# A change to a kernel

A Trainium2 kernel in raw Bass. Each change is traced through the code before it is run; then its result is given, and at the end why.

## The inputs

From the reference program:

~~~python
D_MODEL = 1024
BATCH = 1
SEQ = 256
DEPTH = 2
MEM_LEN = 256
NORM_EPS = 1e-6
SWA_Q_HEADS = 8
SWA_KV_HEADS = 2
SWA_HEAD_DIM = 64
SWA_WINDOW = 128
SWA_BLOCK = 128
ROPE_THETA = 150000.0
MOBA_HEADS = 8
MOBA_HEAD_DIM = 64
MOBA_BLOCK = 256
MOBA_TOPK = 3
MOBA_Q_CHUNK = 64
SSD_D_INNER = D_MODEL
SSD_HEAD_DIM = 64
SSD_HEADS = SSD_D_INNER // SSD_HEAD_DIM
SSD_GROUPS = 2
SSD_D_STATE = 128
SSD_CONV = 4
SSD_CHUNK = 128
DT_MIN = 0.001
DT_MAX = 0.1
X_HEADS = 4
X_HEAD_DIM = D_MODEL // X_HEADS
D_FF = 4 * D_MODEL
N_BRANCH = 3
SWA_Q_W = SWA_Q_HEADS * SWA_HEAD_DIM
SWA_KV_W = SWA_KV_HEADS * SWA_HEAD_DIM
MOBA_W = MOBA_HEADS * MOBA_HEAD_DIM
SSD_BC_W = SSD_GROUPS * SSD_D_STATE
SSD_XBC_W = SSD_D_INNER + 2 * SSD_BC_W
IN_SIZES = (SWA_Q_W, SWA_KV_W, SWA_KV_W, MOBA_W, MOBA_W, MOBA_W, SSD_D_INNER, SSD_XBC_W, SSD_HEADS)
D_IN_PROJ = sum(IN_SIZES)
kernel_name = 'hybrid_swa_moba_ssd_gated_block'
~~~

The reference program's inputs, by name, type and shape:

~~~text
x: float32 [1, 256, 1024]
mem: float32 [1, 256, 1024]
positions: int32 [1, 256]
norm_mix: float32 [2, 1024]
w_in: float32 [2, 1024, 4880]
w_gate: float32 [2, 1024, 3072]
b_gate: float32 [2, 3072]
swa_sinks: float32 [2, 8]
conv_w: float32 [2, 4, 1536]
conv_b: float32 [2, 1536]
dt_bias: float32 [2, 16]
a_log: float32 [2, 16]
d_skip: float32 [2, 16]
ssd_norm: float32 [2, 1024]
w_br_swa: float32 [2, 512, 1024]
w_br_moba: float32 [2, 512, 1024]
w_br_ssd: float32 [2, 1024, 1024]
w_mix_out: float32 [2, 1024, 1024]
norm_cross: float32 [2, 1024]
norm_mem: float32 [2, 1024]
w_cq: float32 [2, 1024, 1024]
w_ckv: float32 [2, 1024, 2048]
w_co: float32 [2, 1024, 1024]
norm_mlp: float32 [2, 1024]
w_up: float32 [2, 1024, 4096]
w_down: float32 [2, 4096, 1024]
final_norm: float32 [1024]
~~~

## The kernel

This version passes the check below. Parts that the changes do not touch are left out, as marked.

~~~python
import math
from contextlib import ExitStack
import numpy as np
import concourse.bass as bass
from concourse import mybir
F32 = mybir.dt.float32
F32R = mybir.dt.float32r
I32 = mybir.dt.int32
ALU = mybir.AluOpType
ACT = mybir.ActivationFunctionType
AX = mybir.AxisListType
P = 128
D = 1024
SEQ = 256
DEPTH = 2
KT = D // P
TT = SEQ // P
EPS = 1e-6
HD = 64
HEADS = 8
SWA_KV = 2
SSD_HEADS = 16
SSD_GROUPS = 2
ROPE_THETA = 150000.0
X_HEADS = 4
D_FF = 4 * D
FF_BLOCKS = D_FF // 512
NEG = -1.0e30
ATT_SCALE = HD ** -0.5
X_SCALE = (D // X_HEADS) ** -0.5
C_QA, C_KVA, C_QB, C_KB, C_VB, C_Z, C_XBC, C_DT = 0, 512, 768, 1280, 1792, 2304, 3328, 4864
PC_NORM = [0, 16, 8, 24]
PC_SSDN, PC_CONVW, PC_CONVB, PC_BGATE, PC_ROWS = 32, 40, 88, 100, 124
PC_DTB, PC_EXPA, PC_DSKIP, PC_SINK, PC_ALL = 124, 140, 156, 172, 180
RING = 3
def make_units():
    units = []
    def unit(kind, orient, weight, row, k_tiles, col, cols, act, index, part=0, first=True, last=True):
        units.append(dict(kind=kind, orient=orient, weight=weight, row=row, kt=k_tiles, col=col, cols=cols,
                          act=act, index=index, first=first, last=last, opens=len(units) - part))
    def stripe_b(kind, weight, col, cols, act, j, k_tiles=(4, 4)):
        for part, kt in enumerate(k_tiles):
            unit(kind, "B", weight, P * sum(k_tiles[:part]), kt, col, cols, act, j, part, part == 0,
                 part == len(k_tiles) - 1)
    def stripes_b(kind, weight, col, act, n):
        for j in range(n):
            stripe_b(kind, weight, col + 512 * j, 512, act, j)
    def stripes_a(kind, weight, col, act, n):
        for j in range(n):
            unit(kind, "A", weight, 0, 8, col + 256 * j, 256, act, j)
    def xbc(j):
        unit("xbc", "A", "w_in", 0, 8, C_XBC + 256 * j, 256, "h", j)
# ... lines 53 to 77 left out
    def up(f):
        for j in range(2):
            unit("up", "A", "w_up", 0, 8, 512 * f + 256 * j, 256, "hf", 2 * f + j)
    def down(f):
        for j in range(2):
            unit("down", "B", "w_down", 512 * f, 4, 512 * j, 512, "relu", 2 * f + j, 0,
                 f == 0, f == FF_BLOCKS - 1)
# ... lines 85 to 90 left out
UNITS = make_units()
NU = len(UNITS)
assert NU % RING == 0
def first_of(kind, index=0):
    return next(u for u, w in enumerate(UNITS) if w["kind"] == kind and w["index"] == index)
U_QA, U_KVA, U_VB = (first_of(k) for k in ("qa", "kva", "vb"))
U_XBC = [first_of("xbc", j) for j in range(6)]
U_Z = [first_of("z", j) for j in range(2)]
U_SWA = U_KVA + 2
U_GATE, U_BRA, U_BRB, U_BRC, U_MIX = (first_of(k) for k in ("gate", "branch_a", "branch_b", "branch_c", "mix"))
U_KX, U_QX, U_VX, U_CO, U_UP = (first_of(k) for k in ("kx", "qx", "vx", "co", "up"))
JOB_SLOT0 = U_SWA + 2
NJOBS = 24
SSD_JOB0, SSD_PAUSE = 16, 2
def job_slot(n):
    return JOB_SLOT0 + n + (SSD_PAUSE if n >= SSD_JOB0 else 0)
def job_at(s):
    return next((n for n in range(NJOBS) if job_slot(n) == s), -1)
SWA_T_SLOT = U_SWA + 1
DT_SLOT = U_VB + 1
ACS_SLOT, BTOK_SLOT, CB_SLOT, STATES_SLOT = U_XBC[3] + 2, U_XBC[4] + 3, U_XBC[5] + 4, U_XBC[5] + 6
XS_SLOTS = (U_Z[1] + 1, U_XBC[5] + 3)
MEM_SQUARE_SLOT, MEM_SCALE_SLOT = U_BRC + 1, U_BRC + 2
NORM_TURN_SLOT = {1: U_MIX, 2: U_QX - 2}
GROUPS = {U_QA: 2, U_CO + 2: 2, NU - 3: 3}
GROUP_ENDS = [u + n - 1 for u, n in GROUPS.items()]
GROUPED = [u + i for u, n in GROUPS.items() for i in range(n)]
CROSS_SLOT0 = U_QX + 1
def job_of(n):
    return n // 8, (n % 8) // 4, n % 4
S_HEAD = SEQ + 4
def head_of(j, i):
    return 2 * j + i
CLOSINGS = [(3, 0, 0, 0), (7, 0, 1, 0), (11, 1, 0, 0), (15, 1, 1, 0),
            (17, 2, 0, 0), (19, 2, 0, 1), (21, 2, 1, 0), (23, 2, 1, 1)]
CLOSE_SLOT = [job_slot(c[0]) + 2 for c in CLOSINGS]
ATTENTION_CLOSINGS, INNER_CLOSINGS, OUTER_CLOSINGS = (0, 1, 2, 3), (6, 7), (4, 5)
TURN_SLOT = [s + (2 if i in INNER_CLOSINGS else 1) for i, s in enumerate(CLOSE_SLOT)]
INNER_SLOTS = (ACS_SLOT, BTOK_SLOT, CB_SLOT) + XS_SLOTS + tuple(TURN_SLOT[i] for i in INNER_CLOSINGS)
assert len(set(INNER_SLOTS)) == len(INNER_SLOTS)
SB_, TB_, OB_, YB_ = 4, 5, 6, 7
def unit_banks(u, w):
    if w["kind"] == "down":
        return [("down", 2 * (w["index"] % 2) + t) for t in range(TT)]
    if w["orient"] == "B":
        return [(w["opens"], t) for t in range(TT)]
    if w["kind"] == "up":
        return [(u, m) for m in range(2)]
    return [(u, i) for i in range(w["cols"] // 256)]
def slot_banks(s):
    out = []
    if s == ACS_SLOT:
        out.append((YB_, ("acs",)))
    if s == CB_SLOT:
        out.append((YB_, ("cb",)))
    if s == BTOK_SLOT:
        out.append((YB_, ("btok",)))
    if s in XS_SLOTS:
        out += [(YB_, ("xs", XS_SLOTS.index(s), 0)), (SB_, ("xs", XS_SLOTS.index(s), 1))]
    for i in INNER_CLOSINGS:
        if s == TURN_SLOT[i]:
            out.append((YB_, ("closeT", i)))
    if s == SWA_T_SLOT:
        out += [(b, ("qkT", i)) for i, b in enumerate((SB_, TB_, OB_))]
    if 0 <= job_at(s) < SSD_JOB0:
        out += [(SB_, ("score", job_at(s), 0)), (TB_, ("score", job_at(s), 1))]
    if 0 <= job_at(s - 1) < SSD_JOB0:
        out.append((YB_, ("probsT", job_at(s - 1))))
    if job_at(s - 2) in [0, 4, 8, 12, 16, 18, 20, 22]:
        out.append((OB_, ("values", job_at(s - 2))))
    if s == STATES_SLOT:
        out += [(YB_, ("states", 0)), (SB_, ("states", 1))]
    for i, (_, branch, tile, group) in enumerate(CLOSINGS):
        if branch == 2 and tile == 1 and s == CLOSE_SLOT[i]:
            out.append((SB_, ("yoff", group)))
    for i in OUTER_CLOSINGS:
        if s == TURN_SLOT[i]:
            out.append((YB_, ("closeT", i)))
    for n in (1, 2):
        if s == NORM_TURN_SLOT[n]:
            out += [(SB_ + b, ("norm", n, b)) for b in range(4)]
# ... lines 172 to 185 left out
    def use(bank, key):
        where[key] = (bank, uses[bank])
        uses[bank] += 1
# ... lines 189 to 191 left out
        for key in unit_banks(u, w):
# ... lines 193 to 199 left out
        for bank, key in slot_banks(u):
            use(bank, key)
    return where, uses
BANK_OF, BANK_USES = make_banks()
class Signal:
    def __init__(self, sem, per_layer, credit=0):
        self.sem, self.per_layer, self.credit = sem, per_layer, credit
    def at(self, l, n):
        assert n + self.credit > 0
        return self.sem, l * self.per_layer + (n + self.credit)
class Steps:
    def __init__(self, eng, sem):
        self.eng, self.sem, self.n = eng, sem, 0
    def mark(self, ins):
        ins.then_inc(self.sem, 1)
        self.n += 1
    def settle(self):
        self.eng.wait_ge(self.sem, self.n)
    def link(self, ins):
        self.mark(ins)
        self.settle()
def trunk(nc, a, out):
    ctx = ExitStack()
    with ctx:
        top = [-(-nc.sbuf_base // 64) * 64]
        def at(name, shape, dtype, offset):
            return nc.alloc_sbuf_tensor_at(name, shape, dtype, offset=offset)
        def region(n_bytes):
            offset = top[0]
            top[0] += n_bytes
            assert top[0] <= nc.sbuf_usable_end, top[0]
            return offset
        def keep(name, shape, dtype=F32):
            size = int(np.prod(shape[1:])) * 4
            return at(name, shape, dtype, region(-(-size // 32) * 32))
# ... lines 235 to 278 left out
        s_sb = keep("s_sb", [P, 2, 2 * S_HEAD])
# ... lines 280 to 308 left out
        row_max = keep("row_max", [P, 2])
# ... lines 310 to 324 left out
        psum = ctx.enter_context(nc.psum_tensor("psum", [P, 8, 512], F32))
        def sem(name):
            return ctx.enter_context(nc.semaphore(name))
# ... lines 328 to 333 left out
        unit_done = Signal(sem("unit_done"), NU, RING)
        bank_full = [sem(f"bank_full{b}") for b in range(8)]
        bank_free = [sem(f"bank_free{b}") for b in range(8)]
        half_ready = sem("half_ready")
        hi_first = Signal(sem("hi_first"), 1)
        tile0_done = Signal(sem("tile0_done"), len(GROUPS))
        mem_scaled = Signal(sem("mem_scaled"), TT)
        sq_done = Signal(sem("sq_done"), 8)
        rstd_done = Signal(sem("rstd_done"), 5)
        htok_done = Signal(sem("htok_done"), TT)
        norm_hi = Signal(sem("norm_hi"), 16)
        roped = Signal(sem("roped"), 4)
        masked = Signal(sem("masked"), 16, 1)
        exp_done = Signal(sem("exp_done"), NJOBS)
        weighed = Signal(sem("weighed"), 8)
        values_done = Signal(sem("values_done"), NJOBS)
        rden_made, probs_scaled = Signal(sem("rden_made"), SSD_JOB0), Signal(sem("probs_scaled"), SSD_JOB0)
        conv_done = Signal(sem("conv_done"), 6)
        conv_tanh = Signal(sem("conv_tanh"), 6)
        xbc_ready = Signal(sem("xbc_ready"), 6)
        z_tanh = Signal(sem("z_tanh"), 4)
        sp_arg = Signal(sem("sp_arg"), 1)
        sp_exp = Signal(sem("sp_exp"), 1)
        adt_ready = Signal(sem("adt_ready"), 1)
        acs_turned = Signal(sem("acs_turned"), 1)
# ... lines 359 to 394 left out
        def norm_place(l, n, b):
            return 4 * n + ((0, 2, 1, 3)[b] if (l, n) == (0, 0) else b) + 1
        def bank(key):
            return psum[:, BANK_OF[key][0], :]
        def is_free(l, key):
            b, k = BANK_OF[key]
            return bank_free[b], l * BANK_USES[b] + (k + 1)
        def is_full(l, key):
            b, k = BANK_OF[key]
            return bank_full[b], l * FULLS[b] + (FULL_OF[key] + 1)
        def is_read(l, key):
            b, k = BANK_OF[key]
            return bank_free[b], l * BANK_USES[b] + (k + 2)
        def wait_lo(eng, l, u):
            if u % NU == 0:
                eng.wait_ge(*lo_first.at(l, 2))
            else:
                eng.wait_ge(*lo_ready.at(l, u))
        def x_left(eng, l, t):
            if l == 0:
                eng.wait_ge(x_loaded[t], 16)
                return
            for j in range(2):
                b, k = BANK_OF[("down", 2 * j + t)]
                assert k == BANK_USES[b] - 1
                eng.wait_ge(bank_free[b], l * BANK_USES[b] + 1)
        def wait_read(eng, l, keys):
            last = {}
            for key in keys:
                b, k = BANK_OF[key]
                if b not in last or k > BANK_OF[last[b]][1]:
                    last[b] = key
            for key in last.values():
                eng.wait_ge(*is_read(l, key))
        def free(key):
            return bank_free[BANK_OF[key][0]]
        def full(key):
            return bank_full[BANK_OF[key][0]]
        FULL_OF, FULLS = {}, [0] * 8
        for key, (b, k) in sorted(BANK_OF.items(), key=lambda kv: (kv[1][0], kv[1][1])):
            if isinstance(key[0], int) or key[0] in ("down", "values"):
                continue
            FULL_OF[key] = FULLS[b]
            FULLS[b] += 1
        weights = {n: a[n] for n in ("w_in", "w_gate", "w_br_swa", "w_br_moba", "w_br_ssd", "w_mix_out",
                                     "w_cq", "w_ckv", "w_co", "w_up", "w_down")}
        acs_rows = nc.dram_tensor("acs_rows", (DEPTH, TT, SSD_HEADS * P), F32, kind="Internal").ap()
        inv = nc.inline_tensor(
            (np.float32(ROPE_THETA) ** (-np.arange(HD // 2, dtype=np.float32) / np.float32(HD // 2)))
            .astype(np.float32)[None, :], "rope_inverse_frequencies")
        block = ctx.enter_context(nc.Block())
        def prev_user(u):
            return u - RING
        def unit_bank(u, i):
            return unit_banks(u, UNITS[u])[i]
        def wide(ap, n):
            return ap.unsqueeze(2).to_broadcast([P, ap.shape[1], n])
        @block.sync
        def _(sp):
            for l in range(DEPTH):
                for u, w in enumerate(UNITS):
# ... lines 456 to 464 left out
                    if n >= SSD_JOB0:
# ... lines 466 to 469 left out
                        else:
                            sp.wait_ge(*decays_made.at(l, n - 1 - SSD_JOB0))
                        _, t, j = job_of(n)
                        sp.dma_start(pT_sb[:, n % 2, :], acs_rows[l, t, 4 * j * P:4 * (j + 1) * P]
# ... lines 474 to 517 left out
        def _(pool):
            POOL_CONSTANTS = (1.0 / D, SSD_GROUPS / D, EPS, -0.5, X_SCALE ** -2 / D, X_SCALE ** -2 * EPS, -1.0)
            NORM_CONSTANTS = ((1.0 / D, EPS, 3), (1.0 / D, EPS, 3), (X_SCALE ** -2 / D, X_SCALE ** -2 * EPS, 3),
# ... lines 521 to 536 left out
            def select(ap, step, base, channel, op, fill):
                pool.affine_select(out=ap, in_=ap, pattern=[[step, P]], compare_op=op, fill=fill, base=base,
                                   channel_multiplier=channel).then_inc(const_made, 1)
# ... lines 540 to 544 left out
            def step(sem, value, ins):
                ins.then_inc(sem, 1)
                pool.wait_ge(sem, value)
            def norm(n, t0, t1, mean_made, made):
                mean, eps, power = NORM_CONSTANTS[n]
                ts = slice(t0, t1)
                step(*mean_made, pool.tensor_scalar(ms[:, n, ts], sq[:, n, ts], mean, eps, ALU.mult, ALU.add))
                pool.tensor_tensor(rstd[:, n, ts], ms[:, n, ts], pool_c[:, power, ts], ALU.pow).then_inc(made, 1)
            def weigh(l, n):
                _, c, q = job_of(n)
                if n == SSD_JOB0:
                    pool.wait_ge(*is_read(l, ("cb",)))
                pool.wait_ge(*exp_done.at(l, n + 1))
                i = SSD_GROUPS * c + q // 2
                s = s_sb[:, n % 2, 0:512].rearrange("p (h k) -> p h k", k=P)
                pool.tensor_tensor(s, s, cbT[:, i:i + 1, :].to_broadcast([P, 4, P]), ALU.mult)\
                    .then_inc(weighed.sem, 1)
# ... lines 562 to 588 left out
        NCONST = 16
        NPAR = 16 * 7
# ... lines 591 to 598 left out
            def hi(l, u):
                w, slot = UNITS[u], u % RING
                n = w["kt"] * w["cols"]
                act.wait_ge(*raw_loaded[slot].at(l, 16 * sum(loads[slot:u + 1:RING])))
                act.wait_ge(*unit_done.at(l, prev_user(u) + 1))
                act.activation(w_hi[:, slot, 0:n], raw[:, slot, 0:n], ACT.Copy).then_inc(hi_ready.sem, 1)
            def hi_half(l, u, part):
                cs = slice(1024 * part, 1024 * (part + 1))
                act.wait_ge(*unit_done.at(l, prev_user(u) + 1))
                if l == 0 and part == 0:
                    act.wait_ge((raw_first, raw_second)[u], 16)
                else:
                    act.wait_ge(*raw_loaded[u].at(l, 16))
                act.activation(w_hi[:, u, cs], raw[:, u, cs], ACT.Copy)\
                   .then_inc(hi_ready.sem if part else (hi_first, hi_second)[u].sem, 1)
            def square(n, t, src, done):
                waste = xdec[:, 512 * t:512 * (t + 1)] if n in (1, 3) else tmp[:, t, :]
                act.activation(waste.bitcast(mybir.dt.bfloat16), src[:, t, :], ACT.Square,
                               accum_out=sq[:, n, t:t + 1]).then_inc(done, 1)
# ... lines 618 to 638 left out
            def out_of_bank(l, key, dst, src=None):
                src = bank(key) if src is None else src
                act.activation(dst, src, ACT.Copy).then_inc(free(key), 1)
            def two(ap):
                return ap.rearrange("p (k n) -> p k n", n=SEQ)
# ... lines 644 to 692 left out
            def relu_high(l, j):
                act.wait_ge(*relu_sq.at(l, j + 1))
                act.activation(relu_hi[:, (j // 2) % 2, 2 * (j % 2):2 * (j % 2) + 2, :], two(pT_sb[:, j % 2, :]),
                               ACT.Copy).then_inc(relu_h.sem, 1)
            def merged_hi(l, j):
                act.wait_ge(*mg_ready.at(l, j + 1))
                act.activation(act_hi[:, 2 * j:2 * j + 2, :], mg_sb[:, 2 * j:2 * j + 2, :], ACT.Copy, scale=0.5)\
                   .then_inc(mg_hi.sem, 1)
            def turned_probs(l, n):
                if not 0 <= n < 16:
                    return
                n_cols = 2 * (job_of(n)[1] + 1) * P
                act.wait_ge(*is_full(l, ("probsT", n)))
                if n >= 2:
                    act.wait_ge(*values_done.at(l, n - 1))
                out_of_bank(l, ("probsT", n), pT_sb[:, n % 2, 0:n_cols], bank(("probsT", n))[:, 0:n_cols])
# ... lines 709 to 724 left out
            def scale_probs(l, n):
                if not 0 <= n < SSD_JOB0:
                    return
                keys = (job_of(n)[1] + 1) * P
                act.wait_ge(*rden_made.at(l, n + 1))
                for i in range(2):
                    s = s_sb[:, n % 2, i * S_HEAD:i * S_HEAD + keys]
                    ins = act.activation(s, s, ACT.Copy, scale=rden[:, n % 2, i:i + 1])
                ins.then_inc(probs_scaled.sem, 1)
# ... lines 734 to 751 left out
            def cross_exps(l, h):
                act.wait_ge(*xmax_ready.at(l, h + 1))
                if h >= 2:
                    act.wait_ge(*is_full(l, ("xprobsT", h - 2)))
                act.wait_ge(*xprobs.at(l, h))
                for t in range(TT):
                    ins = act.activation(s_sb[:, h % 2, t * SEQ:(t + 1) * SEQ],
                                         bank(("xscore", h))[:, t * SEQ:(t + 1) * SEQ], ACT.Exp,
                                         bias=xmax[:, t:t + 1], scale=rstd[:, 2, t:t + 1],
                                         accum_out=xden[:, t:t + 1])
                ins.then_inc(free(("xscore", h)), 1)
            def cross_out_hi(l, h):
                act.wait_ge(*is_full(l, ("xvalues", h)))
                act.activation(o_hi[:, 2 * h:2 * h + 2, :], two(bank(("xvalues", h))), ACT.Copy)\
                   .then_inc(xo_hi.sem, 1)
# ... lines 767 to 792 left out
            def sines():
                act.wait_ge(angle_ready, 1)
                act.activation(cos2[:, :, 0:32], angles[:, 0], ACT.Sin).then_inc(sines_ready, 1)
                act.activation(sin2[:, :, 32:64], angles[:, 1], ACT.Sin).then_inc(sines_ready, 1)
                act.wait_ge(cols_turned, 2)
                act.wait_ge(cols_ready, 1)
                act.activation(half[:], cols[:, :, 0:PC_ROWS], ACT.Copy, scale=0.5).then_inc(half_ready, 1)
                act.wait_ge(half_ready, 1)
                act.wait_ge(heads_loaded, 16 * 4)
# ... lines 802 to 892 left out
        def _(pe):
# ... lines 894 to 898 left out
            def rows_turn():
                pe.wait_ge(par_loaded, NPAR)
                pe.wait_ge(mix_cols, 1)
                for l in range(DEPTH):
                    pe.transpose(psum[:, 2 + l, 0:PC_ROWS], rows[0:PC_ROWS, l, :], ident[0:PC_ROWS, 0:PC_ROWS])\
                      .then_inc(rows_turned, 1)
# ... lines 905 to 1001 left out
                def products(x, w, ks, first=False, last=False):
                    for k in ks:
                        ins = pe.matmul(dst, x[:, 4 * u + k, ts], w[:, k, :], start=first and u == 0 and k == 0,
                                        stop=last and u == 1 and k == ks[-1])
                    return ins
# ... lines 1007 to 1031 left out
            def norm0_turn(l, t, halves=range(2)):
                pe.wait_ge(*htok_done.at(l, t + 1))
                for half in halves:
                    key = ("norm", 0, 2 * t + half)
                    pe.wait_ge(*is_free(l, key))
                    for i in range(4):
                        k = 4 * half + i
                        ins = pe.transpose(bank(key)[:, i * P:(i + 1) * P], h_tok[:, t, k * P:(k + 1) * P], ident[:])
                    ins.then_inc(full(key), 1)
            def norm_turn(l, n, banks=range(4)):
                src = mem_sb if n == 1 else x_sb
                for b in banks:
# ... lines 1044 to 1051 left out
                    for kk in range(2):
                        for t in range(TT):
                            k = 2 * b + kk
                            ins = pe.transpose(bank(key)[:, kk * SEQ + t * P:kk * SEQ + (t + 1) * P],
                                               src[:, t, k * P:(k + 1) * P], ident[:])
                    ins.then_inc(full(key), 1)
            def inner(l, u):
                if u == ACS_SLOT:
# ... lines 1060 to 1067 left out
                    for t in range(TT):
                        ins = pe.matmul(dst[0:SSD_HEADS, (t + 1) * P:(t + 2) * P], a_dt[:, t, :], tri[:],
                                        start=True, stop=True)
                    ins.then_inc(full(("acs",)), 1)
                if u == CB_SLOT:
                    pe.wait_ge(*xbc_ready.at(l, 6))
                    pe.wait_ge(*is_free(l, ("cb",)))
                    for c in range(TT):
                        for g in range(SSD_GROUPS):
                            i = SSD_GROUPS * c + g
                            ins = pe.matmul(bank(("cb",))[:, i * P:(i + 1) * P], xbcT[:, 8 + g, c * P:(c + 1) * P],
                                            xbcT[:, 10 + g, c * P:(c + 1) * P], start=True, stop=True)
                    ins.then_inc(full(("cb",)), 1)
                if u == BTOK_SLOT:
                    pe.wait_ge(*xbc_ready.at(l, 5))
                    pe.wait_ge(*is_free(l, ("btok",)))
                    for g in range(SSD_GROUPS):
                        ins = pe.transpose(bank(("btok",))[:, g * P:(g + 1) * P], xbcT[:, 8 + g, 0:P], ident[:])
                    ins.then_inc(full(("btok",)), 1)
                if u in XS_SLOTS:
                    g = XS_SLOTS.index(u)
                    pe.wait_ge(*xbc_ready.at(l, 4))
                    for t in range(TT):
                        key = ("xs", g, t)
                        pe.wait_ge(*is_free(l, key))
                        for k in range(4):
                            ins = pe.transpose(bank(key)[:, k * P:(k + 1) * P],
                                               xbcT[:, 4 * g + k, t * P:(t + 1) * P], ident[:])
                        ins.then_inc(full(key), 1)
                for i in INNER_CLOSINGS:
                    if u == TURN_SLOT[i]:
# ... lines 1099 to 1101 left out
            def swa_turn(l):
                pe.wait_ge(*roped.at(l, 4))
                for i in range(3):
                    key = ("qkT", i)
                    pe.wait_ge(*is_free(l, key))
                    for kk in range(2):
                        for t in range(TT):
                            k = 2 * i + kk
                            ins = pe.transpose(bank(key)[:, kk * SEQ + t * P:kk * SEQ + (t + 1) * P],
                                               qk_tok[:, t, k * P:(k + 1) * P], ident[:])
                    ins.then_inc(full(key), 1)
            def job_scores(l, n):
                branch, t, j = job_of(n)
                if n == 0:
                    wait_read(pe, l, [("qkT", i) for i in range(1, 3)])
                if n == 8:
                    wait_read(pe, l, [(first_of("qkb", i), 0) for i in range(4)] + [unit_bank(U_VB, t) for t in range(TT)])
                for i in range(2):
                    pe.wait_ge(*is_free(l, ("score", n, i)))
                qk = (qkT_a, qkT_b)[branch]
                k_tile = 4 + (j // 2 if branch == 0 else j)
                for i in range(2):
                    key = ("score", n, i)
                    half_p = slice(i * HD, (i + 1) * HD)
                    pe.matmul(bank(key)[:, 0:(t + 1) * P], qk[half_p, j, t * P:(t + 1) * P],
                              qk[half_p, k_tile, 0:(t + 1) * P], start=True, stop=True).then_inc(full(key), 1)
            def job_turn(l, n):
                branch, t, j = job_of(n)
                key = ("probsT", n)
                pe.wait_ge(*probs_scaled.at(l, n + 1))
                pe.wait_ge(*is_free(l, key))
                for i in range(2):
                    for k in range(t + 1):
                        c, c0 = (i * (t + 1) + k) * P, i * S_HEAD + k * P
                        ins = pe.transpose(bank(key)[:, c:c + P], s_sb[:, n % 2, c0:c0 + P], ident[:])
                ins.then_inc(full(key), 1)
            def job_values(l, n):
                branch, t, j = job_of(n)
                if branch < 2:
                    opens = n - j
                    pe.wait_ge(*is_read(l, ("probsT", n)))
                else:
                    opens = n - j % 2
                    pe.wait_ge(*weighed.at(l, n - 15))
                    if n == 16:
                        wait_read(pe, l, [("xs", 1, 0), ("xs", 1, 1)])
                key = ("values", opens)
                if n == opens:
                    pe.wait_ge(*is_free(l, key))
                if branch == 2:
                    for i in range(4):
                        c = (4 * (j % 2) + i) * HD
                        ins = pe.matmul(bank(key)[:, c:c + HD], s_sb[:, n % 2, i * P:(i + 1) * P],
                                        xdt[:, t, (4 * j + i) * HD:(4 * j + i + 1) * HD], start=True, stop=True)
                else:
                    for k in range(t + 1):
                        for i in range(2):
                            hs = slice(head_of(j, i) * HD, (head_of(j, i) + 1) * HD)
                            v = v_a[:, k, (j // 2) * HD:(j // 2 + 1) * HD] if branch == 0 else v_b[:, k, hs]
                            c = (i * (t + 1) + k) * P
                            ins = pe.matmul(bank(key)[i * HD:(i + 1) * HD, j * P:(j + 1) * P], v,
                                            pT_sb[:, n % 2, c:c + P], start=k == 0, stop=k == t)
                ins.then_inc(values_done.sem, 1)
            def close_turn(l, i):
                key = ("closeT", i)
                pe.wait_ge(*ssd_yn.at(l, i - 3))
                pe.wait_ge(*is_free(l, key))
                for k in range(4):
                    ins = pe.transpose(bank(key)[:, k * P:(k + 1) * P], y_tok[:, k * P:(k + 1) * P], ident[:])
                ins.then_inc(full(key), 1)
            def cross_scores(l, h):
                key = ("xscore", h)
                wait_read(pe, l, ([(U_KX + i, 0) for i in range(4)] if h == 0 else []) + [(U_QX + h, 0)])
                pe.wait_ge(*is_free(l, key))
                for t in range(TT):
                    for kk in range(2):
                        ins = pe.matmul(bank(key)[:, t * SEQ:(t + 1) * SEQ], q_xT[:, 2 * h + kk, t * P:(t + 1) * P],
                                        k_xT[:, 2 * h + kk, :], start=kk == 0, stop=kk == 1)
                ins.then_inc(full(key), 1)
            def cross_turn(l, h):
                key = ("xprobsT", h)
                pe.wait_ge(*xprobs.at(l, h + 1))
                pe.wait_ge(*is_free(l, key))
                for t in range(TT):
                    for m in range(2):
                        ins = pe.transpose(bank(key)[:, m * SEQ + t * P:m * SEQ + (t + 1) * P],
                                           s_sb[:, h % 2, t * SEQ + m * P:t * SEQ + (m + 1) * P], ident[:])
                ins.then_inc(full(key), 1)
            def cross_values(l, h):
                key = ("xvalues", h)
                for t in range(TT):
                    pe.wait_ge(*is_read(l, unit_bank(U_VX + 1 + 2 * (h // 2), t)))
                pe.wait_ge(*is_read(l, ("xprobsT", h)))
                pe.wait_ge(*is_free(l, key))
                for dd in range(2):
                    for m in range(2):
                        c = h * SEQ + dd * P
                        ins = pe.matmul(bank(key)[:, dd * SEQ:(dd + 1) * SEQ], v_x[:, m, c:c + P], pT_x[:, h, m, :],
                                        start=m == 0, stop=m == 1)
                ins.then_inc(full(key), 1)
            for l in range(DEPTH):
                for u in range(NU):
# ... lines 1204 to 1215 left out
                                norm_turn(l, 3, (0, 1))
                            for i in range(GROUPS[u]):
                                if u + i == NU - 1 and t == 1 and l + 1 < DEPTH:
                                    norm0_turn(l + 1, 0)
                                unit(l, u + i, (t,))
                    elif u not in GROUPED:
                        if (l, u) == (0, 2):
                            pe.wait_ge(cols_turned, 2)
                        unit(l, u)
                    h = u - CROSS_SLOT0
                    if u == SWA_T_SLOT:
                        swa_turn(l)
                    if 0 <= job_at(u) < SSD_JOB0:
                        job_scores(l, job_at(u))
                    if 0 <= job_at(u - 1) < SSD_JOB0:
                        job_turn(l, job_at(u - 1))
                    for i, (_, branch, c, g) in enumerate(CLOSINGS):
                        if branch == 2 and c == 1 and u == CLOSE_SLOT[i]:
                            key = ("yoff", g)
                            if g == 1:
                                pe.wait_ge(*is_read(l, ("states", 1)))
                            pe.wait_ge(*is_free(l, key))
                            pe.matmul(bank(key), xbcT[:, 10 + g, P:2 * P], states[:, g, :],
                                      start=True, stop=True).then_inc(full(key), 1)
                    if 0 <= job_at(u - 2):
                        job_values(l, job_at(u - 2))
                    if u == STATES_SLOT:
                        pe.wait_ge(*xdec_ready.at(l, 1))
                        for g in range(SSD_GROUPS):
                            key = ("states", g)
                            pe.wait_ge(*is_free(l, key))
                            pe.matmul(bank(key), b_tok[:, g, :], xdec[:, 512 * g:512 * (g + 1)],
                                      start=True, stop=True).then_inc(full(key), 1)
                    for i in OUTER_CLOSINGS:
                        if u == TURN_SLOT[i]:
                            close_turn(l, i)
                    if 0 <= h < X_HEADS:
# ... lines 1253 to 1261 left out
        def _(dve):
            steps = Steps(dve, dve_steps)
            TWO_PI = 2.0 * math.pi
            PI_PARTS = (6.28125, 0.0019350051879882812, TWO_PI - 6.28125 - 0.0019350051879882812)
            ROUND = 1.5 * 2.0 ** 23
# ... lines 1267 to 1290 left out
            def lo(l, u):
                slot, n = u % RING, UNITS[u]["kt"] * UNITS[u]["cols"]
                dve.wait_ge(*hi_ready.at(l, u + 1))
                dve.tensor_tensor(w_lo[:, slot, 0:n], raw[:, slot, 0:n], w_hi[:, slot, 0:n].bitcast(F32),
                                  ALU.subtract).then_inc(lo_ready.sem, 1)
            def two(ap):
                return ap.rearrange("p (k n) -> p k n", n=SEQ)
            def mem_scale(l):
                dve.wait_ge(*rstd_done.at(l, 3))
                for t in range(TT):
                    dve.tensor_scalar(mem_sb[:, t, :], mem_sb[:, t, :], rstd[:, 1, t:t + 1], None, ALU.mult)\
                       .then_inc(mem_scaled.sem, 1)
# ... lines 1303 to 1393 left out
            def add_to_x(key, t, j):
                xs = x_sb[:, t, 512 * j:512 * j + 512]
                dve.tensor_tensor(xs, xs, bank(key), ALU.add).then_inc(free(key), 1)
            def down_out(l, t, j):
                if (t, j) == (0, 0):
                    dve.wait_ge(*rstd_done.at(l, 5))
                    dve.wait_ge(*tile0_done.at(l, 3))
                if t == 1:
                    dve.wait_ge(*unit_done.at(l, NU - 1 + j))
                key, xs = ("down", 2 * j + t), x_sb[:, t, 512 * j:512 * j + 512]
                dve.scalar_tensor_tensor(xs, bank(key), rstd[:, 3, t:t + 1], xs, ALU.mult, ALU.add)\
                   .then_inc(free(key), 1)
            def start(l):
                def scaled(t):
                    dve.wait_ge(*rstd_done.at(l, t + 1))
                    dve.tensor_scalar(h_tok[:, t, :], x_sb[:, t, :], rstd[:, 0, t:t + 1], None, ALU.mult)\
                       .then_inc(htok_done.sem, 1)
                def lo_half(u, part):
                    cs = slice(1024 * part, 1024 * (part + 1))
                    if part:
                        dve.wait_ge(*hi_ready.at(l, u + 1))
                    else:
                        dve.wait_ge(*(hi_first, hi_second)[u].at(l, 1))
                    made = lo_first if u == 0 else (lo_second, lo_ready)[part]
                    dve.tensor_tensor(w_lo[:, u, cs], raw[:, u, cs], w_hi[:, u, cs].bitcast(F32), ALU.subtract)\
                       .then_inc(made.sem, 1)
# ... lines 1420 to 1448 left out
            def parameters():
                dve.wait_ge(rows_turned, DEPTH)
                dve.tensor_copy(cols[:, 0, KT:PC_ROWS], psum[:, 2, KT:PC_ROWS]).then_inc(cols_turned, 1)
                dve.tensor_copy(cols[:, 1, 0:PC_ROWS], psum[:, 3, 0:PC_ROWS]).then_inc(cols_turned, 1)
                sine_angles()
                dve.wait_ge(heads_loaded, 16 * 4)
                dve.tensor_scalar(cols[:, :, PC_SINK:PC_ALL], cols[:, :, PC_SINK:PC_ALL], 1.0 / ATT_SCALE, None,
                                  ALU.mult).then_inc(cols_ready, 1)
            def sine_tables():
                dve.wait_ge(cols_turned, 2)
                dve.wait_ge(cols_ready, 1)
                dve.wait_ge(const_made, NCONST)
                dve.wait_ge(sines_ready, 2)
                steps.mark(dve.tensor_copy(cos2[:, :, 32:64], cos2[:, :, 0:32]))
                steps.mark(dve.tensor_scalar(sin2[:, :, 0:32], sin2[:, :, 32:64], -1.0, None, ALU.mult))
                steps.settle()
                dve.wait_ge(half_ready, 1)
            def out_gain(t, j):
                key, cs = ("down", 2 * j + t), slice(512 * j, 512 * (j + 1))
                dve.wait_ge(gain_ready, 1)
                b, _ = BANK_OF[key]
                dve.wait_ge(bank_free[b], DEPTH * BANK_USES[b] + 1)
                dve.tensor_tensor(h_tok[:, t, cs], x_sb[:, t, cs], gain[:, cs], ALU.mult).then_inc(gained, 1)
            def out_lower(t):
                dve.wait_ge(rstd_fin, t + 1)
                dve.wait_ge(gained, 2 * t + 1)
                dve.tensor_scalar(h_tok[:, t, 0:512], h_tok[:, t, 0:512], rstd[:, 4, t:t + 1], None, ALU.mult)\
                   .then_inc(fin_ready, 1)
            def evacuate(l, u):
# ... lines 1478 to 1492 left out
                if kind == "qa":
# ... lines 1494 to 1496 left out
                    for t in range(TT):
# ... lines 1498 to 1500 left out
                        steps.settle()
                        dve.wait_ge(*is_read(l, key))
                        dve.wait_ge(*roped.at(l, t + 1))
                elif kind == "kva":
                    for t in range(TT):
# ... lines 1506 to 1509 left out
                        dve.tensor_tensor(sp[:, 2, t * SSD_HEADS:(t + 1) * SSD_HEADS],
                                          src[:, SEQ:SEQ + SSD_HEADS], cols[:, l, PC_DTB:PC_DTB + SSD_HEADS], ALU.add)\
                           .then_inc(free(key), 1)
                        steps.settle()
                        dve.wait_ge(*roped.at(l, 3 + t))
# ... lines 1515 to 1519 left out
                elif kind == "z":
                    for t in range(TT):
                        key = unit_bank(u, t)
                        dve.wait_ge(*z_tanh.at(l, 2 * j + t + 1))
                        dve.scalar_tensor_tensor(z_sb[:, t, 512 * j:512 * j + 512], tmp[:, t, :], 1.0, bank(key),
                                                 ALU.add, ALU.mult).then_inc(free(key), 1)
                elif kind in ("branch_a", "branch_b", "branch_c"):
                    for i, key in enumerate(unit_banks(u, w)):
# ... lines 1528 to 1531 left out
                        if kind == "branch_a":
                            dve.scalar_tensor_tensor(mg, g, 1.0, two(bank(key)), ALU.add, ALU.mult)\
                               .then_inc(free(key), 1)
                            continue
                        part = two(tmp[:, i, :])
                        dve.scalar_tensor_tensor(part, g, 1.0, two(bank(key)), ALU.add, ALU.mult)\
                           .then_inc(free(key), 1)
                        dve.wait_ge(*is_read(l, key))
                        steps.settle()
                        ins = dve.tensor_tensor(mg, mg, part, ALU.add)
# ... lines 1542 to 1550 left out
                elif kind == "up":
                    dve.wait_ge(*up_lo.at(l, j + 1))
                    for m in range(2):
                        key, s = (u, m), tmp[:, j % 2, m * SEQ:(m + 1) * SEQ]
                        dve.tensor_tensor(s, s, bank(key)[:, 0:SEQ], ALU.add).then_inc(free(key), 1)
                    for m in range(2):
                        dve.wait_ge(*is_read(l, (u, m)))
                    x = tmp[:, j % 2, :]
                    dve.scalar_tensor_tensor(pT_sb[:, j % 2, :], x, 0.0, x, ALU.max, ALU.mult)\
                       .then_inc(relu_sq.sem, 1)
            def merged_lo(l, j):
                dve.wait_ge(*mg_hi.at(l, j + 1))
                cs = slice(2 * j, 2 * j + 2)
                dve.scalar_tensor_tensor(act_lo[:, cs, :], mg_sb[:, cs, :], 0.5, act_hi[:, cs, :].bitcast(F32),
                                         ALU.mult, ALU.subtract).then_inc(mg_lo.sem, 1)
            def relu_low(l, j):
                dve.wait_ge(*relu_h.at(l, j + 1))
                f, m = (j // 2) % 2, slice(2 * (j % 2), 2 * (j % 2) + 2)
                dve.tensor_tensor(relu_lo[:, f, m, :], two(pT_sb[:, j % 2, :]), relu_hi[:, f, m, :].bitcast(F32),
                                  ALU.subtract).then_inc(relu_l.sem, 1)
            def job_mask(l, n):
                branch, t, j = job_of(n)
                if n < SSD_JOB0:
                    for i in range(2):
                        dve.wait_ge(*is_full(l, ("score", n, i)))
                else:
                    dve.wait_ge(*acs_spread.at(l, 16 * (n - SSD_JOB0 + 1)))
                if 2 <= n < 18:
                    dve.wait_ge(*is_full(l, ("probsT", n - 2)))
                elif n >= 18:
                    dve.wait_ge(*values_done.at(l, n - 1))
                if branch == 2:
                    if n == 16:
                        dve.wait_ge(*decay_arg.at(l, 1))
                    for i in range(4):
                        h = 4 * j + i
                        ins = dve.scalar_tensor_tensor(s_sb[:, n % 2, i * P:(i + 1) * P],
                                                       pT_sb[:, n % 2, i * P:(i + 1) * P],
                                                       acs[:, t, h:h + 1], mask_ssd[:], ALU.subtract, ALU.min)
                    ins.then_inc(decays_made.sem, 1)
                    return
                dve.wait_ge(*masked.at(l, n))
                dve.memset(mark_sb[:, 1 + n:2 + n], 0.0)
                keys = (t + 1) * P
                mask = (mask_swa, mask_moba)[branch][:, 2 * P - keys:2 * P]
                if branch == 0:
                    c = PC_SINK + head_of(j, 0)
                    sinks = s_sb[:, n % 2, :].rearrange("p (i k) -> p i k", k=S_HEAD)[:, :, keys:keys + 1]
                    steps.mark(dve.tensor_copy(sinks, cols[:, l, c:c + 2].unsqueeze(2)))
                for i in range(2):
                    c, key = i * S_HEAD, ("score", n, i)
                    dve.tensor_tensor_reduce(s_sb[:, n % 2, c:c + keys], bank(key)[:, 0:keys], mask, 1.0,
                                             -3.0e38, ALU.add, ALU.max, row_max[:, i:i + 1]).then_inc(free(key), 1)
                for i in range(2):
                    dve.wait_ge(*is_read(l, ("score", n, i)))
                if branch == 0:
                    c = PC_SINK + head_of(j, 0)
                    steps.link(dve.tensor_tensor(row_max[:], row_max[:], cols[:, l, c:c + 2], ALU.max))
                h = HEADS * t + head_of(j, 0)
                dve.tensor_scalar(neg_max[:, branch, h:h + 2], row_max[:], -ATT_SCALE, None, ALU.mult)\
                   .then_inc(masked.sem, 1)
            def recips(l, n):
                if not 0 <= n < SSD_JOB0:
                    return
                branch, t, j = job_of(n)
                h = HEADS * t + head_of(j, 0)
                dve.wait_ge(*exp_done.at(l, n + 1))
                dve.reciprocal(rden[:, n % 2, :], den[:, branch, h:h + 2]).then_inc(rden_made.sem, 1)
            def close(l, i):
                job, branch, t, g = CLOSINGS[i]
                before = xd_sb[:, g, t, :] if branch == 2 else None
                if branch == 2 and t == 1:
                    key, before = ("yoff", g), tmp[:, 1, :]
                    steps.settle()
                    dve.wait_ge(*is_full(l, key))
                    dve.tensor_tensor(before.rearrange("p (h d) -> p h d", d=HD),
                                      bank(key).rearrange("p (h d) -> p h d", d=HD),
                                      wide(decay[:, 1, 8 * g:8 * g + 8], HD), ALU.mult).then_inc(free(key), 1)
                    dve.wait_ge(*is_read(l, key))
                    steps.link(dve.tensor_tensor(before, before, xd_sb[:, g, t, :], ALU.add))
                dve.wait_ge(*values_done.at(l, job + 1))
                if i > 4:
                    dve.wait_ge(*is_full(l, ("closeT", i - 1)))
                key = ("values", job - 1)
                dve.tensor_tensor(y_tok[:], bank(key), before, ALU.add).then_inc(free(key), 1)
                dve.wait_ge(*is_read(l, key))
                dve.scalar_tensor_tensor(y_tok[:], y_tok[:], 0.5, z_sb[:, t, 512 * g:512 * (g + 1)],
                                         ALU.mult, ALU.mult).then_inc(ssd_y.sem, 1)
# ... lines 1639 to 1645 left out
            def close_lo_part(l, i):
# ... lines 1647 to 1650 left out
                if branch < 2:
                    d_hi, d_lo = ((ya_hi, ya_lo), (yb_hi, yb_lo))[branch]
                    dve.tensor_tensor(d_lo[:, :, ts], bank(key).rearrange("p (k n) -> p k n", n=P),
                                      d_hi[:, :, ts].bitcast(F32), ALU.subtract).then_inc(free(key), 1)
                    return
                for k in range(4):
                    c = PC_SSDN + 4 * g + k
                    ins = dve.scalar_tensor_tensor(yc_lo[:, 4 * g + k, ts], bank(key)[:, k * P:(k + 1) * P],
                                                   cols[:, l, c:c + 1], yc_hi[:, 4 * g + k, ts].bitcast(F32),
                                                   ALU.mult, ALU.subtract)
                ins.then_inc(free(key), 1)
            def cross_out_lo(l, h):
                dve.wait_ge(*xo_hi.at(l, h + 1))
                cs = slice(2 * h, 2 * h + 2)
                dve.tensor_tensor(o_lo[:, cs, :], two(bank(("xvalues", h))), o_hi[:, cs, :].bitcast(F32),
                                  ALU.subtract).then_inc(free(("xvalues", h)), 1)
            def sums_of_adt(l):
                key = ("acs",)
                n = SSD_HEADS
                dve.wait_ge(*is_full(l, key))
                dve.tensor_copy(acsT[:], bank(key)[0:SSD_HEADS, P:P + SEQ]).then_inc(acs_turned.sem, 1)
                steps.link(dve.tensor_copy(acs[:].rearrange("p t h -> p (t h)"), bank(key)[:, 0:2 * n]))
                dve.tensor_tensor(decay[:, 0, :], bank(key)[:, 2 * n:3 * n], acs[:, 0, :], ALU.subtract)\
                   .then_inc(free(key), 1)
                dve.tensor_copy(decay[:, 1, :], acs[:, 1, :]).then_inc(decay_arg.sem, 1)
            def xs_tokens(l, g):
# ... lines 1677 to 1764 left out
_INS = ["x", "mem", "positions", "norm_mix", "w_in", "w_gate", "b_gate", "swa_sinks", "conv_w", "conv_b", "dt_bias",
        "a_log", "d_skip", "ssd_norm", "w_br_swa", "w_br_moba", "w_br_ssd", "w_mix_out", "norm_cross", "norm_mem",
        "w_cq", "w_ckv", "w_co", "norm_mlp", "w_up", "w_down", "final_norm"]
def kernel(**inputs):
# ... lines 1769 to 1772 left out
    for name in _INS:
        arr = np.ascontiguousarray(inputs[name])
        arrays[f"in_{name}_dram"] = arr
        args[name] = nc.dram_tensor(f"in_{name}_dram", arr.shape, mybir.dt.from_np(arr.dtype),
                                    kind="ExternalInput").ap()
    out = nc.dram_tensor("out_0_dram", (1, SEQ, D), F32, kind="ExternalOutput").ap()
# ... lines 1779 to 1782 left out
~~~

## The check

Each version is built for the chip and then run in the instruction-level simulator with its race detector on. The run must end, and the outputs must be finite and agree with the reference within bounds. A version can fail by a data race, a semaphore race, a deadlock, NaN or inf, wrong values, a read of memory that it has not written, or a refusal by the build. The simulator fills memory that was never written with NaN and refuses most reads of bytes that still belong to an earlier tile.

## Change 1, to the kernel above

~~~diff
--- before.py
+++ after.py
@@ -119,6 +119,9 @@
 def job_of(n):
     return n // 8, (n % 8) // 4, n % 4
 S_HEAD = SEQ + 4
+COUPLES = range(0, SSD_JOB0, 2)
+def score_cols(n):
+    return slice((n % 2) * SEQ, (n % 2) * SEQ + (job_of(n)[1] + 1) * P)
 def head_of(j, i):
     return 2 * j + i
 CLOSINGS = [(3, 0, 0, 0), (7, 0, 1, 0), (11, 1, 0, 0), (15, 1, 1, 0),
@@ -152,11 +155,13 @@
             out.append((YB_, ("closeT", i)))
     if s == SWA_T_SLOT:
         out += [(b, ("qkT", i)) for i, b in enumerate((SB_, TB_, OB_))]
-    if 0 <= job_at(s) < SSD_JOB0:
+    if job_at(s) in COUPLES:
         out += [(SB_, ("score", job_at(s), 0)), (TB_, ("score", job_at(s), 1))]
     if 0 <= job_at(s - 1) < SSD_JOB0:
         out.append((YB_, ("probsT", job_at(s - 1))))
-    if job_at(s - 2) in [0, 4, 8, 12, 16, 18, 20, 22]:
+    if job_at(s - 3) in (0, 4, 8, 12):
+        out.append((OB_, ("values", job_at(s - 3))))
+    if job_at(s - 2) in (16, 18, 20, 22):
         out.append((OB_, ("values", job_at(s - 2))))
     if s == STATES_SLOT:
         out += [(YB_, ("states", 0)), (SB_, ("states", 1))]
@@ -1116,15 +1121,17 @@
                     wait_read(pe, l, [("qkT", i) for i in range(1, 3)])
                 if n == 8:
                     wait_read(pe, l, [(first_of("qkb", i), 0) for i in range(4)] + [unit_bank(U_VB, t) for t in range(TT)])
-                for i in range(2):
+                for i in range(2) if n in COUPLES else ():
                     pe.wait_ge(*is_free(l, ("score", n, i)))
                 qk = (qkT_a, qkT_b)[branch]
                 k_tile = 4 + (j // 2 if branch == 0 else j)
                 for i in range(2):
-                    key = ("score", n, i)
+                    key = ("score", n - n % 2, i)
                     half_p = slice(i * HD, (i + 1) * HD)
-                    pe.matmul(bank(key)[:, 0:(t + 1) * P], qk[half_p, j, t * P:(t + 1) * P],
-                              qk[half_p, k_tile, 0:(t + 1) * P], start=True, stop=True).then_inc(full(key), 1)
+                    ins = pe.matmul(bank(key)[:, score_cols(n)], qk[half_p, j, t * P:(t + 1) * P],
+                                    qk[half_p, k_tile, 0:(t + 1) * P], start=True, stop=True)
+                    if n not in COUPLES:
+                        ins.then_inc(full(key), 1)
             def job_turn(l, n):
                 branch, t, j = job_of(n)
                 key = ("probsT", n)
@@ -1225,8 +1232,9 @@
                     h = u - CROSS_SLOT0
                     if u == SWA_T_SLOT:
                         swa_turn(l)
-                    if 0 <= job_at(u) < SSD_JOB0:
-                        job_scores(l, job_at(u))
+                    if job_at(u) in COUPLES:
+                        for n in (job_at(u), job_at(u) + 1):
+                            job_scores(l, n)
                     if 0 <= job_at(u - 1) < SSD_JOB0:
                         job_turn(l, job_at(u - 1))
                     for i, (_, branch, c, g) in enumerate(CLOSINGS):
@@ -1237,7 +1245,10 @@
                             pe.wait_ge(*is_free(l, key))
                             pe.matmul(bank(key), xbcT[:, 10 + g, P:2 * P], states[:, g, :],
                                       start=True, stop=True).then_inc(full(key), 1)
-                    if 0 <= job_at(u - 2):
+                    if job_at(u - 3) in COUPLES:
+                        for n in (job_at(u - 3), job_at(u - 3) + 1):
+                            job_values(l, n)
+                    if job_at(u - 2) >= SSD_JOB0:
                         job_values(l, job_at(u - 2))
                     if u == STATES_SLOT:
                         pe.wait_ge(*xdec_ready.at(l, 1))
@@ -1572,7 +1583,7 @@
                 branch, t, j = job_of(n)
                 if n < SSD_JOB0:
                     for i in range(2):
-                        dve.wait_ge(*is_full(l, ("score", n, i)))
+                        dve.wait_ge(*is_full(l, ("score", n - n % 2, i)))
                 else:
                     dve.wait_ge(*acs_spread.at(l, 16 * (n - SSD_JOB0 + 1)))
                 if 2 <= n < 18:
@@ -1598,11 +1609,16 @@
                     sinks = s_sb[:, n % 2, :].rearrange("p (i k) -> p i k", k=S_HEAD)[:, :, keys:keys + 1]
                     steps.mark(dve.tensor_copy(sinks, cols[:, l, c:c + 2].unsqueeze(2)))
                 for i in range(2):
-                    c, key = i * S_HEAD, ("score", n, i)
-                    dve.tensor_tensor_reduce(s_sb[:, n % 2, c:c + keys], bank(key)[:, 0:keys], mask, 1.0,
-                                             -3.0e38, ALU.add, ALU.max, row_max[:, i:i + 1]).then_inc(free(key), 1)
-                for i in range(2):
-                    dve.wait_ge(*is_read(l, ("score", n, i)))
+                    c, key = i * S_HEAD, ("score", n - n % 2, i)
+                    ins = dve.tensor_tensor_reduce(s_sb[:, n % 2, c:c + keys], bank(key)[:, score_cols(n)], mask, 1.0,
+                                                   -3.0e38, ALU.add, ALU.max, row_max[:, i:i + 1])
+                    if n in COUPLES:
+                        steps.mark(ins)
+                    else:
+                        ins.then_inc(free(key), 1)
+                steps.settle()
+                for i in range(2) if n not in COUPLES else ():
+                    dve.wait_ge(*is_read(l, ("score", n - 1, i)))
                 if branch == 0:
                     c = PC_SINK + head_of(j, 0)
                     steps.link(dve.tensor_tensor(row_max[:], row_max[:], cols[:, l, c:c + 2], ALU.max))
~~~

### Trace

1. Hunks in order.
- `COUPLES` = 0, 2, ..., 14; `score_cols(n)` = columns (n%2)·256 to (n%2)·256+(t+1)·128 of a score bank.
- `slot_banks`: score keys in banks 4 and 5 only for even jobs; `("values", n)` for n = 0, 4, 8, 12 in bank 6 moves from slot(n)+2 to slot(n)+3.
- `job_scores`: `is_free` wait on even jobs only; key `n - n % 2`; `full` incremented by odd jobs only.
- PE loop: both scores of a couple at slot(n); both `job_values` at slot(n)+3; SSD values unchanged.
- `job_mask`: waits on the couple's `is_full`; the odd job frees the banks, the even job marks `steps`; new `steps.settle()`.

2. Slots. With J = `JOB_SLOT0`, slot(n) = J+n for n<16 and J+n+2 after that. Per slot PE runs `unit`, scores, `job_turn`, values. J: scores 0, 1. J+1: turn 0. J+2: scores 2, 3, turn 1. J+3: turn 2, values 0, values 1. J+4: scores 4, 5, turn 3. J+5: turn 4, values 2, 3. In general turn n sits at J+n+1; for even n, values n moved from J+n+2 to J+n+3, behind turn n+2 in the same slot. Odd values stay at J+n+2.

3. Score columns. t=0: 0:128 and 256:384; t=1: 0:256 and 256:512, inside 512 fp32. Jobs n and n+1 share branch and t, since 4 and 8 are even. Does the second `start=True` spoil the first job's scores? The Trainium skill, PSUM — Partial Sum Buffer, states that the flag clears the written-bits and leaves the data; each matmul is a single group on its own columns. Head i always goes to its own bank, so the two row tiles stay apart as in `key = ("score", n - n % 2, i)`.

4. Score semaphores. One `full` per couple and bank, on the odd matmul; the Trainium skill, TensorE: Matmul & The Clock Gate, states that matmuls complete in program order, so it covers the even one. `FULL_OF` is built from `BANK_OF`, which now holds eight score keys per bank. One `free` per couple, from the odd job. The even job's reads end at `steps.settle()` before the odd job starts on DVE. `is_read(l, ("score", n - 1, i))` orders the odd job's `row_max` read. These counts balance.

5. Can scores 2, 3 at J+2 get their banks? PE waits `is_free(("score", 2, i))`, that is the reduces of `job_mask(1)`. These need `masked.at(l, 1)`, given by `job_mask(0)`, and the couple's `full` from slot J. The DVE loop order is left out; from the printed lines no later PE work is needed.

6. Does turn 2 at J+3 pass? It waits `probs_scaled.at(l, 3)` and `is_free(("probsT", 2))` on bank 7. The second is the release of the bank's previous user, `("probsT", 1)` or a key behind it, given by `turned_probs(1)`, which has no `values_done` wait as n<2. The first needs `scale_probs(2)` on ACT. If the unseen ACT order put `turned_probs(2)` ahead of it the passing code would itself block, as `turned_probs(2)` waits on turn 2. Turn 2 goes through.

7. `turned_probs(2)` waits `values_done.at(l, 1)`, the end of values 0, before overwriting `pT_sb[:, 0]`. Values 0 comes directly after turn 2 on PE and waits only `is_read(("probsT", 0))` and `is_free(("values", 0))`. ACT stalls until values 0 ends, then copies. Values 1 waits `is_read(("probsT", 1))`, given earlier in ACT's order. No cycle here; turn 3 at J+4 finds bank 7 freed. `values_done` increments keep the order 0, 1, 2, ..., 23, so each count names the same job. `turned_probs(3)` waits for count 2, values 1, which guards `pT_sb[:, 1]`.

8. Middle trip with a closing. `CLOSE_SLOT` for jobs 3, 7, 11, 15 is J+5, J+9, J+13, J+17, and the odd values 3, 7, 11, 15 still run in those slots. Values 4 opens at J+7 instead of J+6, waiting `is_free(("values", 4))`, later than before and so looser. The order of keys in bank 6 is unchanged: qkT 2, values 0, 4, 8, 12, 16. `close_hi_part` and the head of `close_lo_part` are left out.

9. Bank 7 inside units. `inner` takes bank 7 for acs, btok, cb and xs during `unit(l, u)`. At slot J+n+2 (n even, so the slot of turn n+1) such a key follows `("probsT", n)` from the slot before, and its `is_free` needs `turned_probs(n)`, which needs values n−2, run at J+n+1, earlier on PE. At slot J+n+1 the previous key is `("probsT", n−1)`, needing values n−3 at J+n−1. Both are already issued.

10. Last trips. J+14: scores 14, 15, turn 13. J+15: turn 14, values 12, 13. J+16: turn 15. J+17: values 14, 15. Job 16 has slot J+18, values 16 at J+20. Who guards `pT_sb[:, 0]` against the SP load for job 16? Values 14 reads it at J+17, one slot later than before. The printed `else` covers later jobs with `decays_made`; the wait for the first SSD jobs lies in lines 466 to 469, left out. A wait on `values_done` keeps its meaning by step 7. `job_mask(16)` and `job_mask(17)` wait `is_full(("probsT", 14/15))` for `s_sb`, unchanged.

11. Stall risk from ACT. `turned_probs(n)` for even n≥2 now blocks ACT on values n−2, in the same slot as turn n it already waited on. Between them PE waits only on step 7's two conditions, plus yoff, which falls at J+23 and later. For n−2 = 4, 8, 12, `is_free(("values", n−2))` needs the closing of the previous group, slotted at J+n against this J+n+1, so one slot earlier. `job_mask(n+1)` on DVE now frees banks PE needs at J+n+2; previously scores n+2 in that slot needed the same call.

12. Banks 4 and 5 at odd slots hold no score now, and a couple holds them until `job_mask(n+1)`. An xs or states key in bank 4 at `unit` of slot J+n+1 would wait on `job_mask(n+1)`, which needs `is_full(("probsT", n−1))`, issued at J+n. Its place in DVE's left-out loop could lie behind work that needs that unit; the printed lines show no such cycle.

13. Weighing. No fault is certain on the printed lines. The riskiest new access is the odd job's matmul into a bank the even job's reduce reads, closed by `dve.wait_ge(*is_full(l, ("score", n - n % 2, i)))` with `full` on the odd matmul. What remains is a possible deadlock through the left-out engine loops, then a race on `pT_sb` at step 10. The forecast is a pass.

Verdict before the run: it passes the check (chance of passing: 72 in 100).

### Result

The version passed the check. It also gave the right result on a Trainium2 chip.

## Why change 1 passed

A near version failed with a data race:

~~~text
PsumBankConflict: PSUM bank conflict (core 0): DVE READ(psum) and the earlier PE WRITE(psum) both use PSUM bank 4, partitions 0-31, and nothing orders them: the earlier instruction is PE instruction #294 and engine DVE is only synchronized with PE instructions through #293.
Prior Instruction I-2725 :  PE Matmult out=[dt.float32@psum_set+2304:[[4096, 128], [1, 128]]] in=[dt.float32@qkT_a_58_set+1024:[[1536, 64], [1, 128]], dt.float32@qkT_a_58_set+256:[[1536, 64], [1, 128]]] start_tensor_calc=True stop_tensor_calc=True tile_size=(64, 128) tile_position=(0, 0)  update:S[scored0]++1
[cut]
~~~

From that version to this one:

~~~diff
--- before.py
+++ after.py
@@ -349,5 +349,4 @@
         norm_hi = Signal(sem("norm_hi"), 16)
         roped = Signal(sem("roped"), 4)
-        scored = [Signal(sem(f"scored{i}"), SSD_JOB0) for i in range(2)]
         masked = Signal(sem("masked"), 16, 1)
         exp_done = Signal(sem("exp_done"), NJOBS)
@@ -439,5 +438,5 @@
         FULL_OF, FULLS = {}, [0] * 8
         for key, (b, k) in sorted(BANK_OF.items(), key=lambda kv: (kv[1][0], kv[1][1])):
-            if isinstance(key[0], int) or key[0] in ("down", "values", "score"):
+            if isinstance(key[0], int) or key[0] in ("down", "values"):
                 continue
             FULL_OF[key] = FULLS[b]
@@ -1130,7 +1129,8 @@
                     key = ("score", n - n % 2, i)
                     half_p = slice(i * HD, (i + 1) * HD)
-                    pe.matmul(bank(key)[:, score_cols(n)], qk[half_p, j, t * P:(t + 1) * P],
-                              qk[half_p, k_tile, 0:(t + 1) * P], start=True, stop=True)\
-                      .then_inc(scored[i].sem, 1)
+                    ins = pe.matmul(bank(key)[:, score_cols(n)], qk[half_p, j, t * P:(t + 1) * P],
+                                    qk[half_p, k_tile, 0:(t + 1) * P], start=True, stop=True)
+                    if n not in COUPLES:
+                        ins.then_inc(full(key), 1)
             def job_turn(l, n):
                 branch, t, j = job_of(n)
@@ -1584,5 +1584,5 @@
                 if n < SSD_JOB0:
                     for i in range(2):
-                        dve.wait_ge(*scored[i].at(l, n + 1))
+                        dve.wait_ge(*is_full(l, ("score", n - n % 2, i)))
                 else:
                     dve.wait_ge(*acs_spread.at(l, 16 * (n - SSD_JOB0 + 1)))
~~~

The weak place is the shared score bank. A couple's two jobs write columns `score_cols(n)` of the same banks 4 and 5, back to back on PE. The Trainium skill, PSUM — Partial Sum Buffer, states the deciding rule: a TensorE write and a VectorE read collide on one bank and quadrant even at disjoint columns. The message applies the same rule.

The near version incremented `scored[i]` on every score matmul, and `job_mask` waited `scored[i].at(l, n + 1)`, so an even job began after its own matmuls only. I-2725 writes `psum_set+2304`, which is 4·512+256: bank 4, columns 256:384. Its operands at +1024 and +256 of `qkT_a` are `k_tile` 4 and j=1, so it is job 1, head 0. The DVE read is likely job 0's `tensor_tensor_reduce` on columns 0:128, synchronized only through #293.

Here `if n not in COUPLES: ins.then_inc(full(key), 1)` signals on the odd job's matmul alone, and both jobs wait `is_full(l, ("score", n - n % 2, i))` for both heads. No reduce starts before the couple's last write to its bank; matmuls complete in program order, so the even write is covered too. Only the odd job's reduce increments `free(key)`, after the even job's `steps.settle()`, which holds back the next couple's writes.

The trace in hindsight. Steps 4 and 13 decided it: step 13 named the odd job's matmul against the even job's reduce, and the `is_full` wait that orders them, though it never stated the bank collision rule. Step 11 is false in "yoff, which falls at J+23 and later": `CLOSE_SLOT` of jobs 21 and 23 is J+25 and J+27. Step 12 is wrong to place a states key at `unit`: the printed PE loop issues it under `if u == STATES_SLOT:`, after `job_values`. Steps 5, 6, 8, 10 and 12 rested on left-out lines. The pass settles, for the simulator's run, the deadlock doubt of step 12 and the `pT_sb` race doubt of step 10; the chip run separately gave right values.

To carry over. When two matmul outputs are packed into different columns of one PSUM bank and quadrant, check that every reader is ordered against the last matmul into that bank, not only after the one that wrote its own columns.
